# A change to a kernel

A Trainium2 kernel in raw Bass. Each change is traced through the code before it is run; then its result is given, and at the end why.

## The inputs

From the reference program:

~~~python
D_MODEL = 1024
BATCH = 1
SEQ = 512
DEPTH = 1
SSD_EXPAND = 2
D_INNER = SSD_EXPAND * D_MODEL
SSD_HEAD_DIM = 64
SSD_HEADS = D_INNER // SSD_HEAD_DIM
SSD_GROUPS = 8
SSD_STATE = 128
SSD_CONV = 5
SSD_CHUNK = 128
CONV_DIM = D_INNER + 2 * SSD_GROUPS * SSD_STATE
ATTN_HEAD_DIM = 64
ATTN_Q_HEADS = D_MODEL // ATTN_HEAD_DIM
ATTN_KV_HEADS = 4
ATTN_WIDTH = ATTN_Q_HEADS * ATTN_HEAD_DIM
KV_WIDTH = ATTN_KV_HEADS * ATTN_HEAD_DIM
WINDOW = 128
BLOCK = 128
N_BUCKETS = 32
MAX_DISTANCE = 128
D_FF = 4 * D_MODEL
EPS = 1e-6
IN_SPLITS = (D_INNER, CONV_DIM, 2 * SSD_HEADS, ATTN_WIDTH, KV_WIDTH, KV_WIDTH, 2 * D_MODEL)
N_IN = sum(IN_SPLITS)
N_MEM = 256
MIX_WIDTH = D_MODEL
M_HEADS = 4
M_WIDTH = MIX_WIDTH // 2
M_DV = M_WIDTH // M_HEADS
M_DK = M_DV // 2
CONV_K = 4
CHUNK = 64
F_BIAS_LO = 3.0
F_BIAS_HI = 6.0
A_HEADS = 4
A_DV = 128
A_WIDTH = A_HEADS * A_DV
Q_LORA = 256
KV_LORA = 128
NOPE_DIM = 128
ROPE_DIM = 64
A_QK = NOPE_DIM + ROPE_DIM
ROPE_THETA = 10000.0
X_HEADS = 4
def setup_inputs(seed=0):
    out = dict(first_inputs(seed))
    for name, value in second_inputs(seed + 1).items():
        if name != "x":
            out[name + "_2"] = value
    return out
def setup_inputs(seed=0):
    import zlib
    import numpy as np
    out = dict(_drawn_inputs(seed))
    spreads = {}
    factors = {'d_skip': 2.787,
     'attn_sink': 8.0,
     'norm_mix_g_2': 4.614,
     'conv_b_2': 7.895,
     'b_igate_2': 64.0,
     'm_out_g_2': 8.0,
     'cq_norm_g_2': 8.0,
     'ckv_norm_g_2': 6.325,
     'qk_norm_q_2': 8.0,
     'qk_norm_k_2': 8.0,
     'a_out_g_2': 7.409,
     'norm_x_g_2': 8.0,
     'norm_mem_g_2': 8.0,
     'xq_norm_g_2': 8.0,
     'xk_norm_g_2': 8.0,
     'norm_ffn_g_2': 4.51}
    for name, (base, spread) in spreads.items():
        noise = np.random.default_rng([zlib.crc32(name.encode()), seed]).standard_normal(out[name].shape)
        drawn = base * np.exp(spread * noise) if base else spread * noise
        out[name] = __import__('jax').numpy.asarray(drawn.astype(out[name].dtype))
    for name, factor in factors.items():
        out[name] = (out[name] * factor).astype(out[name].dtype)
    return out
~~~

## The kernel

This version passes the check below. Parts that the changes do not touch are left out, as marked.

~~~python
from contextlib import ExitStack
import numpy as np
import concourse.bass as bass
from concourse import mybir
F32 = mybir.dt.float32
F32R = mybir.dt.float32r
I32 = mybir.dt.int32
ALU = mybir.AluOpType
ACT = mybir.ActivationFunctionType
AX = mybir.AxisListType
P = 128
S = 512
T = S // P
D = 1024
DB = D // P
EPS = 1e-6
NEG = -1e30
D_INNER, GROUPS, STATE, HEADS, HD = 2048, 8, 128, 32, 64
R = HEADS // GROUPS
# ... lines 20 to 28 left out
BUCKETS, WINDOW = 32, 128
D_FF = 4 * D
M_HEADS, M_DV, M_DK = 4, 128, 64
CONV2 = 4
IF0, CQ0, CKV0, KR0, IN2 = 1536, 1544, 1800, 1928, 1992
A_HEADS, NOPE, ROPE, A_DV = 4, 128, 64, 128
A_QK = NOPE + ROPE
X_HEADS, X_HD, N_MEM = 4, 128, 256
ARENA = 10240
PIECES = 4
def build_program(nc, io, out):
    ctx = ExitStack()
    with ctx:
        def sb(name, shape, dt=F32):
            return ctx.enter_context(nc.sbuf_tensor(name, shape, dt))
        semaphores = {}
        def sem(name):
            if name not in semaphores:
                semaphores[name] = ctx.enter_context(nc.semaphore(name))
            return semaphores[name]
        raw = sb("w_raw", [P, 2, 2048])
        w_hi = sb("w_hi", [P, 2, 2048], F32R)
        w_lo = sb("w_lo", [P, 2, 2048], F32R)
        h_hi = sb("h_hi", [P, DB, S], F32R)
        h_lo = sb("h_lo", [P, DB, S], F32R)
        with nc.sbuf_tensor("a_free_hi", [P, 16, S], F32) as a_free_hi, nc.sbuf_tensor("a_free_lo", [P, 16, S], F32) as a_free_lo:
# ... lines 55 to 59 left out
        banks = [ctx.enter_context(nc.psum_tensor(f"bank{i}", [P, 512], F32)) for i in range(8)]
        ident = sb("ident", [P, P])
        m_le = sb("m_le", [P, P])
        m_ge = sb("m_ge", [P, P])
        m_gt = sb("m_gt", [P, P], F32R)
# ... lines 65 to 71 stand in the diff
        small = sb("small", [P, 128])
        ones = one[:].broadcast_to([P, P])
# ... lines 74 to 76 left out
        def A(off, n):
            return arena[:, off:off + n]
        xa = xT[:].rearrange("p b s -> p (b s)")
        col_at = {}
        col_loads = []
        ncol = 0
# ... lines 83 to 89 left out
        def colv(name, i=0, n=1, p0=0, p1=P):
            c = col_at[name] + i
            return cols[p0:p1, c:c + n]
# ... lines 93 to 115 left out
        column("ffn", blocks_of(io["norm_ffn_g_2"][0]), 8)
        column("qn", io["qk_norm_q_2"][:, 0:NOPE], 1)
# ... lines 118 to 126 stand in the diff
        col_at["d_skip"] = ncol
        wide_loads.append((ncol, 32, io["d_skip"][0]))
        ncol += 32
        col_at["dt_bias"] = ncol
        wide_loads.append((ncol, 64, io["dt_bias"][0].rearrange("d h -> (d h)")))
        ncol += 64
# ... lines 133 to 138 stand in the diff
        col_at["pos"] = ncol
        ncol += T
# ... lines 141 to 145 left out
        col_turned = sem("col_turned")
        def col_tile_rows(i):
# ... lines 148 to 154 stand in the diff
                mm = pe.transpose(bank[:, (i - first) * P:(i - first) * P + n], col_in[0:n, i, :], ident[0:n, 0:n])
            mm.then_inc(col_turned, 1)
# ... lines 157 to 162 left out
        def cols_sync(sp, loads, loaded):
# ... lines 164 to 171 stand in the diff
        class Linear:
            made = []
            panels = blocks = 0
# ... lines 175 to 180 stand in the diff
                Linear.made.append(self)
# ... lines 182 to 184 left out
        w_in2 = rows_of(io["w_in_2"][0])
        def column_panels(w, c0, n, width=256):
# ... lines 187 to 199 left out
        L_ssd = []
# ... lines 201 to 204 left out
        L_gate_ssd = Linear(4, DB, 256, [0, 128], column_panels(w_in, GATE0, 4))
# ... lines 206 to 219 left out
        def mlp_linears(w1, w2):
# ... lines 221 to 224 left out
                            tall(w2, half * 16, D)))
# ... lines 226 to 242 stand in the diff
        wo_x = rows_of(io["wo_x_2"][0])
        L_ox = Linear(2, 4, 512, [0, 128, 256, 384], column_panels(wo_x, 0, 2, 512))
        L_mlp.append(mlp_linears(io["w_ff1_2"][0], io["w_ff2_2"][0]))
        raw_landed = [sem("raw_landed0"), sem("raw_landed1")]
        split_hi = sem("split_hi")
        split_ready = sem("split_ready")
        acc_ready = sem("acc_ready")
        acc_free = sem("acc_free")
        const_loaded = sem("const_loaded")
# ... lines 252 to 261 left out
        def landed_at(panel):
            return 16 * sum(L.parts * len([i for i in range(L.n) if L.p0 + i <= panel and (panel - L.p0 - i) % 2 == 0])
                            for L in Linear.made)
        def last_block(panel):
            for L in Linear.made:
                if L.p0 <= panel < L.p0 + L.n:
                    return L.b0 + (panel - L.p0 + 1) * L.nb
            raise ValueError(panel)
# ... lines 270 to 276 left out
        def dve_link(ins):
            steps["dve"] += 1
            ins.then_inc(dve_steps, 1)
            nc.vector.wait_ge(dve_steps, steps["dve"])
        def counted(semaphore, before):
            return lambda k: (semaphore, before + k + 1)
        def pe_panel(pe, L, i, j0, X, koff=0, ntok=S, only=None, ready=None, ks=None):
# ... lines 284 to 306 left out
        def pe_panel_rows(pe, L, i, X, ready, koff=0):
# ... lines 308 to 313 left out
            for k in range(L.kb):
                pe.wait_ge(*ready(k))
                for blk, off in blocks:
                    c = k * L.w + off
                    wh, wl = w_hi[:, slot, c:c + P], w_lo[:, slot, c:c + P]
                    for n, (a, b) in enumerate(((wh, xh), (wh, xl), (wl, xh))):
                        mm = pe.matmul(banks[blk % 4][:], a, b[:, koff + k, :], start=(k == 0 and n == 0), stop=(k == L.kb - 1 and n == 2))
                    if k == L.kb - 1:
                        mm.then_inc(acc_ready, 1)
        def pe_panel_with_root(pe, L, i):
            pe_panel(pe, L, i, i, h_x, only=0)
            root_sum_pe(pe)
# ... lines 326 to 334 stand in the diff
                    continue
                blk = L.b0 + i * L.nb + j
                pe.wait_ge(acc_free, blk - 3)
# ... lines 338 to 346 stand in the diff
            body = 4 // L.nb if L.nb < 4 else 1
# ... lines 348 to 355 left out
        def acc(L, b, p0=0, p1=P, n=S):
            return banks[(L.b0 + b) % 4][p0:p1, 0:n]
        warmed = sem("warmed")
        preloads = {"n": 0}
        def preload(act, func):
            if preloads["n"]:
                act.wait_ge(warmed, preloads["n"])
            preloads["n"] += 1
            act.activation(warm[:], one[:], func).then_inc(warmed, 1)
        h_x = (h_hi, h_lo)
        a_x = (a_hi, a_lo)
# ... lines 367 to 369 left out
        def pe_to_features(pe, src, tiles, nb, ring=banks[4:8], ready=None, first=0):
# ... lines 371 to 380 left out
        def act_to_features(act, dst, d0, nb, gain, tiles, ring=banks[4:8], first=0):
            for b in range(first, nb):
                n = tp_n["act"]
                tp_n["act"] += 1
                act.wait_ge(tp_ready, n + 1)
                scale = gain(b) if gain else 1.0
                act.activation(dst[0][:, d0 + b, 0:tiles * P], ring[b % len(ring)][:, 0:tiles * P], ACT.Copy,
                               scale=scale).then_inc(tp_hi, 1)
        def dve_to_features(dve, dst, d0, nb, gain, tiles, ring=banks[4:8], first=0):
# ... lines 390 to 404 left out
        ss, var, rstd = small[:, 0:16], small[:, 16:32], small[:, 32:48]
        def act_row_stats(act, pieces, n, landed=None):
# ... lines 407 to 415 left out
        def dve_row_stats(dve, n, width, per=1):
# ... lines 417 to 430 left out
        nx_sq, nx_acc, nx_sum, nx_root, nx_hi, nx_lo, nx_add = (sem(f"nx_{k}") for k in ("sq", "acc", "sum", "root", "hi", "lo", "add"))
        NSQ, NACC = [A(8192, 512), A(8704, 512)], A(9216, 512)
        nx_inverse, nx_row, nx_post = sem("nx_diag"), sem("nx_row"), sem("nx_post")
        nstat, NROW = small[:, 104:104 + T], banks[5]
# ... lines 435 to 486 left out
        RROW = NORM_ROW["mix2"]
        def unscaled_act(act, gain, ready, dst=h_x, slow=False):
# ... lines 489 to 500 left out
        def unscaled_dve(dve, gain, b, dst=h_x):
# ... lines 502 to 630 left out
        def softplus_tail(dve, e, u, lnu, d1, m, out_lp):
            dve_link(dve.tensor_scalar(d1, u, -1.0, None, ALU.add))
            dve_link(dve.tensor_scalar(m, d1, 0.0, None, ALU.is_equal))
            dve_link(dve.tensor_tensor(d1, d1, m, ALU.add))
            dve_link(dve.reciprocal(d1, d1))
            dve_link(dve.tensor_tensor(d1, d1, lnu, ALU.mult))
            dve_link(dve.tensor_tensor(d1, d1, m, ALU.add))
            dve_link(dve.tensor_tensor(out_lp, d1, e, ALU.mult))
# ... lines 639 to 883 left out
        gn_sum, gn_mean, gn_sqrt, gn_root = (sem(f"gn_{k}") for k in ("sum", "mean", "sqrt", "root"))
# ... lines 885 to 924 left out
        def ssd_stage_pe(pe):
# ... lines 926 to 941 left out
            for b in range(6, DB):
# ... lines 943 to 954 stand in the diff
                conv_center_act(act, 0, b)
# ... lines 956 to 1438 left out
        def split_act(act, src, d, n=S):
            sp_n["act"] += 1
            act.activation(a_hi[:, d, 0:n], src, ACT.Copy).then_inc(sp_hi, 1)
        def split_dve(dve, src, d, n=S):
            sp_n["dve"] += 1
            dve.wait_ge(sp_hi, sp_n["dve"])
            dve.tensor_tensor(a_lo[:, d, 0:n], src, a_hi[:, d, 0:n].bitcast(F32), ALU.subtract).then_inc(sp_lo, 1)
        def flat(t, b0, n):
            return t[:, b0:b0 + n, :].rearrange("p b s -> p (b s)")
        QM = A(0, 1024).rearrange("p (b s) -> p b s", b=2)
# ... lines 1449 to 1458 stand in the diff
        EWS = [EW, flat(a_free_hi, 8, 3)]
# ... lines 1460 to 1464 left out
        CQT = A(7444, 1024).rearrange("p (t f) -> p t f", t=T)
        CKT = A(8468, 768).rearrange("p (t f) -> p t f", t=T)
# ... lines 1467 to 1469 left out
        QT = [flat(t, 0, 3)[:, 768 * i:768 * (i + 1)] for t in (a_free_hi, a_free_lo) for i in range(2)]
# ... lines 1471 to 1476 stand in the diff
        OA = A(0, 2048).rearrange("p (t f) -> p t f", t=T)
# ... lines 1478 to 1485 stand in the diff
            a, k, c = (A(2048 + 128 * i, 128) for i in range(3))
# ... lines 1487 to 1512 left out
        def rope_gains_pool(pool):
            pool.wait_ge(lt["sin"], 3)
            pool.wait_ge(gains_loaded, 32)
            for first, c_table, s_table in ((ROPE, AK, BK), (0, AQ, BQ)):
                g1, g2 = (m_ge[:, first + 32 * i:first + 32 * i + 32].unsqueeze(1).broadcast_to([P, T, 32]) for i in range(2))
                for dst, wave, gain in ((c_table[:, :, 0:32], COS, g1), (c_table[:, :, 32:64], COS, g2),
                                        (s_table[:, :, 0:32], SINM, g2), (s_table[:, :, 32:64], SINP, g1)):
                    pool.tensor_tensor(dst, wave, gain, ALU.mult).then_inc(lt["table"], 1)
        def rotate_dve(dve, x, other, c_table, s_table, outs):
            dve.tensor_tensor(other[:, :, 0:32], x[:, :, 32:64], s_table[:, :, 0:32], ALU.mult)
            dve_link(dve.tensor_tensor(other[:, :, 32:64], x[:, :, 0:32], s_table[:, :, 32:64], ALU.mult))
            dve_link(dve.tensor_tensor(x, x, c_table, ALU.mult))
# ... lines 1525 to 1543 stand in the diff
                    ins.then_inc(ml["conv"], 1)
# ... lines 1545 to 1618 stand in the diff
        def q_block_act(act, i):
            t, j = i // 2, i % 2
            bank = acc(L_uq, i, 0, P, 384)
            act.wait_ge(acc_ready, L_uq.b0 + i + 1)
# ... lines 1623 to 1637 left out
            dve.tensor_reduce(lstat[:, c + 4:c + 6], sq[:, :, NOPE:A_QK], AX.X, ALU.add).then_inc(lt["red"], 1)
        def q_norm_dve(dve, t):
# ... lines 1640 to 1647 left out
            tables = (w[:, t:t + 1, :].broadcast_to([P, A_HEADS, ROPE]) for w in (AQ, BQ))
# ... lines 1649 to 1669 stand in the diff
        def k_norm_dve(dve):
            dve.wait_ge(lt["root"], T + 2)
# ... lines 1672 to 1675 left out
                dve.tensor_tensor(k, k, r, ALU.mult).then_inc(lt["kn"], 1)
# ... lines 1677 to 1705 left out
        def up_pe(pe, L, i, k0, width):
            t, j = i // 2, i % 2
            blk = L.b0 + i
            tok = slice(t * P, (t + 1) * P)
            pe.wait_ge(acc_free, blk - 3)
            for k in range(L.kb):
                c = k * L.w + j * width
                wh, wl = (w[:, L.p0 % 2, c:c + width] for w in (w_hi, w_lo))
                for n, (a, b) in enumerate(((a_hi, wh), (a_lo, wh), (a_hi, wl))):
                    mm = pe.matmul(banks[blk % 4][:, 0:width], a[:, k0 + k, tok], b, start=(k == 0 and n == 0), stop=(k == L.kb - 1 and n == 2))
            mm.then_inc(acc_ready, 1)
# ... lines 1717 to 1736 stand in the diff
            pe_to_features(pe, CKT, T, 1, banks[6:7])
            pe.wait_ge(lt["kr"], 1)
            for t in range(T):
                mm = pe.transpose(banks[7][:, t * P:(t + 1) * P], KR2[:, t, :], ident[:])
            mm.then_inc(lt["kr"], 1)
# ... lines 1742 to 1748 stand in the diff
            pe.wait_ge(split_ready, L_uq.p0 + 1)
# ... lines 1750 to 1752 left out
            pe.wait_ge(split_ready, L_ukv.p0 + 1)
            for i in range(2 * T):
                up_pe(pe, L_ukv, i, 10, 512)
# ... lines 1756 to 1765 stand in the diff
                for bs in range(T):
# ... lines 1767 to 1778 left out
                for bj in range(T):
# ... lines 1780 to 1786 left out
                    mm.then_inc(ml["num"], 1)
        def mlstm_bc_pe(pe, h):
            if h:
# ... lines 1790 to 1796 stand in the diff
            dve.tensor_tensor(MDIAG[h % 2].rearrange(blocks, t=T), banks[7][:].rearrange(blocks, t=T),
                              MMASK.unsqueeze(1).broadcast_to([P, T, P]), ALU.add).then_inc(ml["arg"], 1)
        def mlstm_exp_act(act, h):
            act.wait_ge(ml["arg"], h + 1)
            if h >= 2:
                act.wait_ge(ml["num"], 4 * (h - 1))
            for bs in range(T):
                c, n, g = EOFF[bs], S - bs * P, GCOL[:, bs, h:h + 1]
                ins = act.activation(EWS[h % 2][:, c:c + P], MDIAG[h % 2][:, bs * P:(bs + 1) * P], ACT.Exp, bias=g)
                if n > P:
# ... lines 1807 to 1829 stand in the diff
                    act.wait_ge(ml["pe"], 1)
                    act.activation(GCOL, banks[6][:, 0:16].rearrange("p (t h) -> p t h", t=T), ACT.Copy)
                    act.activation(NCOL, banks[6][:, 16:32].rearrange("p (t h) -> p t h", t=T), ACT.Copy).then_inc(ml["act"], 1)
                if i >= 3 and i % 2:
# ... lines 1834 to 1849 stand in the diff
                else:
# ... lines 1851 to 1855 left out
            act.drain().then_inc(ml["ss"], 1)
            act.wait_ge(ml["ss"], 1)
            act.activation(rstd[:, 0:16], ss[:, 0:16], ACT.Sqrt, scale=1.0 / M_DV, bias=eps_col).then_inc(ml["root"], 1)
        def mlstm_dve(dve):
# ... lines 1860 to 1867 stand in the diff
            for i in range(2 * T):
                q_sums_dve(dve, i)
                if i >= 3 and i % 2:
# ... lines 1871 to 1877 stand in the diff
            mlstm_arg_dve(dve, 0)
# ... lines 1879 to 1973 left out
        def sums_pe(pe, col, squares, p0=0, tiles=T):
# ... lines 1975 to 1988 left out
        def scale_dve(dve, n, outs, p0=0, tiles=T):
# ... lines 1990 to 1994 left out
        XVT = A(2048, 1024).rearrange("p (h s) -> p h s", h=4)
        XK = A(4096, 1024).rearrange("p (h s) -> p h s", h=4)
# ... lines 1997 to 2091 left out
        def _(sp):
            cols_sync(sp, first_cols, first_cols_loaded)
            for L in Linear.made:
# ... lines 2095 to 2097 left out
                def load(i, j0):
                    idx = L.p0 + i
                    slot = (L.p0 + j0) % 2
# ... lines 2101 to 2107 stand in the diff
                            n = L.w // 2
                            sp.dma_start(dst[:, :, half * n:(half + 1) * n], src).then_inc(raw_landed[slot], 16)
# ... lines 2110 to 2117 left out
        def _(pool):
# ... lines 2119 to 2133 left out
            def beside(panel):
                for make, g, c in masks_before.get(panel, ()):
                    make(pool, g, c)
                if panel == L_out2.p0:
                    memory_pool(pool)
# ... lines 2139 to 2145 stand in the diff
                    beside(idx)
                pool.wait_ge(raw_landed[slot], landed)
# ... lines 2148 to 2157 stand in the diff
                for k in range(PIECES):
                    part = slice(k * n, (k + 1) * n)
                    if not by_act:
                        pool.wait_ge(split_hi, high * PIECES + (k + 1))
                    ins = pool.tensor_tensor(w_lo[:, slot, part], raw[:, slot, part], w_hi[:, slot, part].bitcast(F32), ALU.subtract)
                ins.then_inc(split_ready, 1)
            for L in Linear.made:
                size = L.kb * L.w
                def split_panel(i):
                    idx = L.p0 + i
# ... lines 2168 to 2265 left out
    nb = BUCKETS // 2
# ... lines 2267 to 2274 left out
def kernel(**inputs):
# ... lines 2276 to 2278 left out
    arrays, io = {}, {}
    for name, a in {**inputs, **constants()}.items():
        a = np.ascontiguousarray(a)
        arrays[f"in_{name}"] = a
        io[name] = nc.dram_tensor(f"in_{name}", a.shape, mybir.dt.from_np(a.dtype), kind="ExternalInput").ap()
# ... lines 2284 to 2287 left out
~~~

## The check

Each version is built for the chip and then run in the instruction-level simulator with its race detector on. The run must end, and the outputs must be finite and agree with the reference within bounds. A version can fail by a data race, a semaphore race, a deadlock, NaN or inf, wrong values, a read of memory that it has not written, or a refusal by the build. The simulator fills memory that was never written with NaN and refuses most reads of bytes that still belong to an earlier tile. The race detector takes semaphore waits and drains, with what follows from them, as order. Queue order serves between TensorE's matmuls and transposes, except in the row-tile case below; on another engine it does not order a compute instruction's write after an earlier compute instruction's read, whatever the distance. It also counts as data races, when nothing orders them, two engines on one PSUM bank and 32-partition quadrant, reads included; two matmuls from different row tiles of one tiling mode into one bank and quadrant; and two Pool instructions in which different Q7 cores both read or both write the same 16 partitions, the cores being counted from each operand's start partition. A wait on an engine's compute instruction covers its earlier compute instructions. Most reads of SBUF or PSUM bytes last written under another tensor's name are refused, padding included.

## Change 1, to the kernel above

~~~diff
--- before.py
+++ after.py
@@ -65,7 +65,7 @@
         m_lt = sb("m_lt", [P, P], F32R)
         one = sb("one", [P, 1])
         cmask = sb("cmask", [P, S])
-        cols = sb("cols", [P, 620])
+        cols = sb("cols", [P, 624])
         table = sb("rel_table", [P, 16])
         warm = sb("warm", [P, 1])
         lstat = sb("latent_stats", [P, 64])
@@ -118,9 +118,6 @@
         column("kn", io["qk_norm_k_2"][:, 0:NOPE], 1)
         col_rows = ncol
         ncol = (ncol // P + 1) * P
-        col_at["ib"], col_at["fb"] = ncol, ncol + 1
-        part_loads = [(0, ncol, io["b_igate_2"].rearrange("o h -> h o")), (0, ncol + 1, io["b_fgate_2"].rearrange("o h -> h o"))]
-        ncol += 2
         col_at["sink"] = ncol
         wide_loads = [(ncol, 16, io["attn_sink"][0])]
         ncol += 16
@@ -133,6 +130,9 @@
         col_at["a_log"] = ncol
         wide_loads.append((ncol, 64, io["a_log"][0].rearrange("d h -> (d h)")))
         ncol += 64
+        col_at["if_bias"] = ncol
+        wide_loads += [(ncol, M_HEADS, io["b_igate_2"][0]), (ncol + M_HEADS, M_HEADS, io["b_fgate_2"][0])]
+        ncol += 2 * M_HEADS
         col_at["inv"] = ncol
         wide_loads.append((ncol, 32, io["rope_inv"]))
         ncol += 32
@@ -148,7 +148,7 @@
             return max(c + n for c, n, _ in col_loads if c // P == i) - i * P
         first_cols = [load for load in col_loads if load[0] < P]
         later_cols = [load for load in col_loads if load[0] >= P]
-        n_const_loads = len(later_cols) + len(part_loads) + len(wide_loads)
+        n_const_loads = len(later_cols) + len(wide_loads)
         def cols_pe(pe, first, last, bank):
             for i in range(first, last):
                 n = col_tile_rows(i)
@@ -164,8 +164,6 @@
             for c, n, ap in loads:
                 sp.dma_start(col_in[c % P:c % P + n, c // P, :], ap).then_inc(loaded, 16)
         def wide_sync(sp):
-            for p0, c, ap in part_loads:
-                sp.dma_start(cols[p0:p0 + ap.shape[0], c:c + 1], ap).then_inc(const_loaded, 16)
             for c, n, ap in wide_loads:
                 sp.dma_start(cols[:, c:c + n], ap.partition_broadcast(P)).then_inc(const_loaded, 16)
         first_cols_loaded, cols_ready = sem("first_cols_loaded"), sem("cols_ready")
@@ -175,6 +173,7 @@
             def __init__(self, n, kb, w, offs, src):
                 self.n, self.kb, self.w, self.offs, self.src = n, kb, w, offs, src
                 self.parts = 1
+                self.pieces = None
                 self.p0, self.b0, self.nb = Linear.panels, Linear.blocks, len(offs)
                 Linear.panels += n
                 Linear.blocks += n * len(offs)
@@ -226,17 +225,19 @@
             return out
         L_mlp = [mlp_linears(io["w_mlp_in"][0], io["w_mlp_out"][0])]
         L_u = Linear(2, DB, 256, [0, 128], column_panels(w_in2, 0, 2))
-        L_if = Linear(1, DB, P, [0], lambda i: [w_in2[:, :, c:c + 64] for c in (IF0, IF0 + M_HEADS)])
         L_cq = Linear(1, DB, 256, [0, 128], lambda i: w_in2[:, :, CQ0:CQ0 + 256])
-        L_ckv = Linear(1, DB, 192, [0, 64], lambda i: w_in2[:, :, CKV0:IN2])
-        L_qk = Linear(1, M_HEADS, P, [0] * M_HEADS, lambda i: [io[w][0].rearrange("h p e -> p h e") for w in ("wq_m_2", "wk_m_2")])
+        L_if = Linear(1, DB, P, [0], lambda i: w_in2[:, :, IF0:IF0 + P])
+        L_low = Linear(1, DB, 256, [0] * (T // 2 + M_HEADS), None)
+        LOW_W, QK0 = 192, DB * 192
+        L_low.parts = 3
+        L_low.pieces = [(0, DB, LOW_W, 0, LOW_W, w_in2[:, :, CKV0:IN2])]
+        for n, w in enumerate(("wq_m_2", "wk_m_2")):
+            L_low.pieces.append((QK0, M_HEADS, P, n * 64, 64, io[w][0].rearrange("h p e -> p h e")))
         L_v = Linear(2, DB, 256, [0, 128], column_panels(w_in2, 512, 2))
         L_uq = Linear(1, 2, 768, [0] * 2 * T, lambda i: rows_of(io["w_uq_2"][0]))
         L_gate_m = [Linear(1, DB, 256, [0, 128], column_panels(w_in2, 1024, 1))]
         L_ukv = Linear(1, 1, 1024, [0] * 2 * T, lambda i: rows_of(io["w_ukv_2"][0]))
         L_gate_m.append(Linear(1, DB, 256, [0, 128], column_panels(w_in2, 1280, 1)))
-        for L in (L_if, L_qk):
-            L.parts = 2
         L_out2 = full(io["w_out_2"][0], D)
         L_kvx = full(io["wkv_x_2"][0], D)
         L_qx = full(io["wq_x_2"][0], 512)
@@ -326,9 +327,10 @@
             pe_panel(pe, L, i, i, h_x, only=1, ks=range(0, 4))
             root_row_pe(pe)
             pe_panel(pe, L, i, i, h_x, only=1, ks=range(4, DB))
-        def pe_panel_tokens(pe, L, i, j0, X, only=None):
+        def pe_panel_tokens(pe, L, i, j0, X, only=None, width=None):
             xh, xl = X
             slot = (L.p0 + j0) % 2
+            width = width or L.w
             pe.wait_ge(split_ready, L.p0 + i + 1)
             for j in range(T // 2):
                 if only is not None and j != only:
@@ -338,9 +340,9 @@
                 for t in range(2):
                     tok = slice((2 * j + t) * P, (2 * j + t + 1) * P)
                     for k in range(L.kb):
-                        wh, wl = (w[:, slot, k * L.w:(k + 1) * L.w] for w in (w_hi, w_lo))
+                        wh, wl = (w[:, slot, k * width:(k + 1) * width] for w in (w_hi, w_lo))
                         for n, (a, b) in enumerate(((xh, wh), (xl, wh), (xh, wl))):
-                            mm = pe.matmul(banks[blk % 4][:, t * L.w:(t + 1) * L.w], a[:, k, tok], b,
+                            mm = pe.matmul(banks[blk % 4][:, t * width:(t + 1) * width], a[:, k, tok], b,
                                            start=(k == 0 and n == 0), stop=(k == L.kb - 1 and n == 2))
                 mm.then_inc(acc_ready, 1)
         def pe_linear(pe, L, X, koff=0, ntok=S, ready=None):
@@ -943,12 +945,12 @@
                 ssd_block_pe(pe, GROUPS, b)
             pe.wait_ge(y_done, 4 * GROUPS)
             gnorm_pe(pe, GROUPS - 1)
-        HIGH_FIRST, HIGH_END = L_ssd[1][1].p0, L_gate_ssd.p0
+        HIGH_BY_ACT = list(range(L_ssd[1][1].p0, L_gate_ssd.p0)) + [L_low.p0, L_v.p0, L_v.p0 + 1] + [L.p0 for L in L_gate_m]
         high_by_act = sem("high_by_act")
-        def split_high_act(act, L):
-            slot, size = L.p0 % 2, L.kb * L.w
-            act.wait_ge(raw_landed[slot], landed_at(L.p0))
-            act.wait_ge(acc_ready, last_block(L.p0 - 2))
+        def split_high_act(act, L, i=0):
+            slot, size = (L.p0 + i) % 2, L.kb * L.w
+            act.wait_ge(raw_landed[slot], landed_at(L.p0 + i))
+            act.wait_ge(acc_ready, last_block(L.p0 + i - 2))
             act.activation(w_hi[:, slot, 0:size], raw[:, slot, 0:size], ACT.Copy).then_inc(high_by_act, 1)
         def ssd_stage_act(act):
             for b in range(4):
@@ -1449,10 +1451,13 @@
         KM = A(1024, 1024).rearrange("p (b s) -> p b s", b=2)
         RING = [A(2048, 512), A(2560, 512)]
         EW = A(3072, 1280)
-        ROW = [r[0:4, :] for r in (a_free_hi[:, 12, :], a_free_hi[:, 15, :], EW[:, 0:512], A(4352, 512), EW[:, 512:1024], RING[0], RING[1])]
+        ROW = [r[0:4, :] for r in (EW[:, 0:512], A(4352, 512), EW[:, 512:1024], RING[0])]
+        GATE_ROWS = a_free_hi[0:2 * M_HEADS, 15, :]
+        GATES = A(9236, 32).rearrange("p (t g) -> p t g", t=T)
+        GATE_PARTS = [A(9268 + 16 * i, 16).rearrange("p (t h) -> p t h", t=T) for i in range(7)]
         VM = A(4864, T * 5 * 129).rearrange("p (t h f) -> p t h f", t=T, h=5)
         OM = A(7444, 2048).rearrange("p (t f) -> p t f", t=T)
-        CONV_IN = [a_free_hi[:, 13, :], a_free_hi[:, 14, :]]
+        CONV_IN = [a_free_hi[:, b, :] for b in (13, 14, 5, 6)]
         GCOL = small[:, 72:88].rearrange("p (t h) -> p t h", t=T)
         NCOL = small[:, 88:104].rearrange("p (t h) -> p t h", t=T)
         EOFF = (0, 512, 896, 1152)
@@ -1471,6 +1476,7 @@
         RT = [A(3072 + 256 * t, 256) for t in range(T)]
         KT = [RING[0], RING[1], a_free_lo[:, 3, :], a_free_hi[:, 15, :]]
         SQUARES = [a_free_hi[:, 3, :], a_free_hi[:, 12, :]]
+        K_SQUARES = [a_free_hi[:, b, 256 * i:256 * (i + 1)].rearrange("p (h f) -> p h f", h=2) for b in (3, 12) for i in range(2)]
         VL = flat(a_free_lo, 11, 4).rearrange("p (h t f) -> p h t f", h=A_HEADS, t=T)
         QN, KN = a_free_hi[:, 4:8, :], a_free_lo[:, 4:8, :]
         QR, KR = a_free_hi[:, 13:15, :], a_free_lo[:, 15, :]
@@ -1478,8 +1484,8 @@
         free6 = [t[:, b, :] for t in (a_free_hi, a_free_lo) for b in (8, 9, 10)]
         AMEM = free6[0:4], free6[4:6]
         MEMB = A(2048, 2048)
-        ml = {k: sem("ms_" + k) for k in ("conv", "uc", "qk", "act", "dve", "pe", "arg", "exp", "w", "num", "out", "bc", "head", "ss", "root")}
-        lt = {k: sem("lt_" + k) for k in ("ang", "sin", "table", "ss", "root", "low", "kr", "red", "qn", "k", "kn", "turn", "kept")}
+        ml = {k: sem("ms_" + k) for k in ("gates", "rows", "conv", "uc", "qk", "act", "dve", "pe", "arg", "exp", "w", "num", "out", "bc", "head", "ss", "root")}
+        lt = {k: sem("lt_" + k) for k in ("ang", "sin", "table", "ss", "root", "inverse", "low", "kr", "red", "qn", "k", "kn", "turn", "kept")}
         la = {k: sem("la_" + k) for k in ("sq", "sum", "root", "inverse", "row", "out")}
         SUM_BANK, ROW_RING = banks[4], banks[5:8]
         def rope_tables_dve(dve):
@@ -1525,19 +1531,25 @@
             for o in outs:
                 ins = dve.tensor_tensor(o, x, other, ALU.add)
             return ins
+        def conv_in_dve(dve, b):
+            dve.wait_ge(acc_ready, L_u.b0 + b + 1)
+            dve.tensor_tensor(CONV_IN[b], acc(L_u, b), RROW, ALU.mult).then_inc(acc_free, 1)
         def conv_dve2(dve):
+            conv_in_dve(dve, 0)
+            conv_in_dve(dve, 1)
+            dve.wait_ge(acc_free, L_u.b0 + 2)
             for b in range(5):
                 if b < 4:
-                    dst = RING[b % 2]
-                    src = CONV_IN[b % 2]
-                    dve.wait_ge(acc_ready, L_u.b0 + b + 1)
+                    dst, src = RING[b % 2], CONV_IN[b]
                     if b >= 2:
                         dve.wait_ge(sp_lo, b - 1)
-                    dve.tensor_tensor(src, acc(L_u, b), RROW, ALU.mult).then_inc(acc_free, 1)
-                    dve.wait_ge(acc_free, L_u.b0 + b + 1)
                     dve_link(dve.tensor_scalar(dst, src, colv(f"conv2_w{CONV2 - 1}", b), colv("conv_b2", b), ALU.mult, ALU.add))
                     for k in range(CONV2 - 1):
                         sh = CONV2 - 1 - k
+                        if b == 0 and k == CONV2 - 2:
+                            conv_in_dve(dve, 2)
+                            conv_in_dve(dve, 3)
+                            dve.wait_ge(acc_free, L_u.b0 + 4)
                         ins = dve.scalar_tensor_tensor(dst[:, sh:S], src[:, 0:S - sh], colv(f"conv2_w{k}", b), dst[:, sh:S], ALU.mult, ALU.add)
                         if k < CONV2 - 2:
                             dve_link(ins)
@@ -1545,74 +1557,85 @@
                 if b:
                     dve.wait_ge(ml["uc"], b)
                     split_dve(dve, RING[(b - 1) % 2], b - 1)
-        def conv_act2(act):
-            for b in range(4):
-                act.wait_ge(ml["conv"], b + 1)
-                act.activation(RING[b % 2], RING[b % 2], ACT.Silu).then_inc(ml["uc"], 1)
-                act.wait_ge(ml["uc"], b + 1)
-                split_act(act, RING[b % 2], b)
-        def gates_in_dve(dve):
-            i_, f_ = ROW[0], ROW[1]
-            dve.wait_ge(acc_ready, L_if.b0 + 1)
-            dve_link(dve.tensor_tensor(i_, acc(L_if, 0, 0, 4), RROW[0:4], ALU.mult))
-            dve.tensor_tensor(f_, acc(L_if, 0, 64, 68), RROW[64:68], ALU.mult).then_inc(acc_free, 1)
-            dve_link(dve.tensor_scalar(i_, i_, colv("ib", 0, 1, 0, 4), None, ALU.add))
-            dve.wait_ge(acc_free, L_if.b0 + 1)
-            dve_link(dve.tensor_scalar(f_, f_, colv("fb", 0, 1, 0, 4), None, ALU.add))
+        def conv_act2(act, b):
+            act.wait_ge(ml["conv"], b + 1)
+            act.activation(RING[b % 2], RING[b % 2], ACT.Silu).then_inc(ml["uc"], 1)
+            act.wait_ge(ml["uc"], b + 1)
+            split_act(act, RING[b % 2], b)
+        def gates_in_act(act):
+            act.wait_ge(acc_ready, L_if.b0 + 1)
+            act.activation(GATE_ROWS, acc(L_if, 0, 0, 2 * M_HEADS), ACT.Copy).then_inc(acc_free, 1)
         def gates_dve(dve):
-            i_, f_, r2, r3, r4, r5, m = ROW
-            dve.scalar_tensor_tensor(r2, f_, -1.0, f_, ALU.mult, ALU.min).then_inc(ml["dve"], 1)
+            r2, e, u, lnu, d1, m, lf = GATE_PARTS
+            f = GATES[:, :, M_HEADS:2 * M_HEADS]
+            dve.wait_ge(ml["gates"], 1)
+            for t in range(T):
+                ins = dve.scalar_tensor_tensor(GATES[:, t, :], banks[4][:, 8 * t:8 * t + 8], nstat[:, t:t + 1], colv("if_bias", 0, 8), ALU.mult, ALU.add)
+            dve_link(ins)
+            dve.scalar_tensor_tensor(r2, f, -1.0, f, ALU.mult, ALU.min).then_inc(ml["dve"], 1)
             dve.wait_ge(ml["act"], 1)
-            dve.tensor_scalar(r4, r3, 1.0, None, ALU.add).then_inc(ml["dve"], 1)
+            dve.tensor_scalar(u, e, 1.0, None, ALU.add).then_inc(ml["dve"], 1)
             dve.wait_ge(ml["dve"], 2)
             dve.wait_ge(ml["act"], 2)
-            softplus_tail(dve, r3, r4, r5, r2, m, r3)
-            dve_link(dve.scalar_tensor_tensor(f_, f_, 0.0, r3, ALU.min, ALU.subtract))
+            softplus_tail(dve, e, u, lnu, d1, m, e)
+            dve.scalar_tensor_tensor(lf, f, 0.0, e, ALU.min, ALU.subtract).then_inc(ml["dve"], 1)
+        def gate_rows_dve(dve):
+            r2, r3, r4, r5 = ROW
+            dve.wait_ge(ml["rows"], 1)
             zero = cmask[0:4, 0:1].broadcast_to([4, S])
-            dve_link(dve.tensor_tensor_scan(r4, f_, zero, 0.0, ALU.add, ALU.add))
-            dve_link(dve.tensor_tensor(r2, i_, r4, ALU.subtract))
+            dve_link(dve.tensor_tensor_scan(r4, banks[5][0:4, :], zero, 0.0, ALU.add, ALU.add))
+            dve_link(dve.tensor_tensor(r2, banks[6][0:4, :], r4, ALU.subtract))
             dve_link(dve.tensor_tensor_scan(r3, r2, r2, 0.0, ALU.max, ALU.max))
             dve_link(dve.tensor_tensor(r5, r4, r3, ALU.add))
             dve_link(dve.tensor_scalar(r3, r3, -1.0, None, ALU.mult))
             dve.drain().then_inc(ml["dve"], 1)
         def gates_act(act):
+            r2, e, u, lnu = GATE_PARTS[0:4]
             act.wait_ge(ml["dve"], 1)
-            act.activation(ROW[3], ROW[2], ACT.Exp).then_inc(ml["act"], 1)
+            act.activation(e, r2, ACT.Exp).then_inc(ml["act"], 1)
             act.wait_ge(ml["dve"], 2)
-            act.activation(ROW[5], ROW[4], ACT.Ln).then_inc(ml["act"], 1)
-        def tokens_act(act, L, i, dst, func=ACT.Copy):
+            act.activation(lnu, u, ACT.Ln).then_inc(ml["act"], 1)
+        def tokens_act(act, L, i, dst, func=ACT.Copy, width=None, only=None):
+            width = width or L.w
             for j in range(T // 2):
+                if only is not None and j != only:
+                    continue
                 act.wait_ge(acc_ready, L.b0 + i * L.nb + j + 1)
                 for t in range(2):
                     row = 2 * j + t
                     out_ = dst(row)
-                    src = acc(L, i * L.nb + j)[:, t * L.w:(t + 1) * L.w]
+                    src = acc(L, i * L.nb + j)[:, t * width:(t + 1) * width]
                     if len(out_.shape) == 3:
                         src = src.rearrange("p (h f) -> p h f", h=out_.shape[1])
                     ins = act.activation(out_, src, func, scale=nstat[:, row:row + 1])
                 ins.then_inc(acc_free, 1)
-        def low_rank_act(act):
-            tokens_act(act, L_cq, 0, lambda t: CQT[:, t, :])
-            tokens_act(act, L_ckv, 0, lambda t: CKT[:, t, :])
-            act.wait_ge(acc_free, L_ckv.b0 + 2)
+        def cq_act(act, j):
+            tokens_act(act, L_cq, 0, lambda t: CQT[:, t, :], only=j)
+        def ckv_act(act, j):
+            tokens_act(act, L_low, 0, lambda t: CKT[:, t, :], width=LOW_W, only=j)
+        def low_rank_squares_act(act):
+            act.wait_ge(acc_free, L_low.b0 + 2)
             unused = flat(a_free_hi, 4, 4)
             for c, n, src in ((0, 256, CQT), (4, 128, CKT[:, :, 0:128]), (8, 64, CKT[:, :, 128:192])):
                 for t in range(T):
-                    w = 256 * (c + t)
-                    act.activation(unused[:, w // 2:w // 2 + n] if c else a_free_lo[:, 4 + t, 0:n], src[:, t, :], ACT.Square, accum_out=lstat[:, c + t:c + t + 1])
+                    w = 128 * (c + t)
+                    act.activation(unused[:, w:w + n] if c else a_free_lo[:, 4 + t, 0:n], src[:, t, :], ACT.Square, accum_out=lstat[:, c + t:c + t + 1])
             act.drain().then_inc(lt["ss"], 1)
             act.wait_ge(lt["ss"], 1)
             for c, n in ((0, 256), (4, 128), (8, 64)):
                 ins = act.activation(lstat[:, c:c + T], lstat[:, c:c + T], ACT.Sqrt, scale=1.0 / n, bias=eps_col)
             ins.then_inc(lt["root"], 1)
+        def low_rank_scale_act(act):
+            act.wait_ge(lt["inverse"], 1)
+            for t in range(T):
+                act.activation(CQT[:, t, :], CQT[:, t, :], ACT.Copy, scale=lstat[:, t:t + 1])
+            for t in range(T):
+                ins = act.activation(CKT[:, t, 0:128], CKT[:, t, 0:128], ACT.Copy, scale=lstat[:, 4 + t:5 + t])
+            ins.then_inc(lt["low"], 1)
         def low_rank_dve(dve):
             dve.wait_ge(lt["root"], 1)
-            dve_link(dve.reciprocal(lstat[:, 0:12], lstat[:, 0:12]))
-            for t in range(T):
-                dve.tensor_scalar(CQT[:, t, :], CQT[:, t, :], lstat[:, t:t + 1], None, ALU.mult)
-            for t in range(T):
-                ins = dve.tensor_scalar(CKT[:, t, 0:128], CKT[:, t, 0:128], lstat[:, 4 + t:5 + t], None, ALU.mult)
-            ins.then_inc(lt["low"], 1)
+            dve.reciprocal(lstat[:, 0:12], lstat[:, 0:12]).then_inc(lt["inverse"], 1)
+            dve.wait_ge(lt["inverse"], 1)
             dve_link(dve.tensor_tensor(KX, CKT[:, :, 128:192], lstat[:, 8:12].unsqueeze(2).broadcast_to([P, T, ROPE]), ALU.mult))
             dve.wait_ge(lt["table"], 8)
             rotate_dve(dve, KX, TURNED[1], AK, BK, [KR2[:, :, 0:64], KR2[:, :, 64:128]]).then_inc(lt["kr"], 1)
@@ -1649,21 +1672,17 @@
             rotate_dve(dve, TURNED[0], TURNED[1], *tables, [RT[t].rearrange("p (h f) -> p h f", h=A_HEADS)]).then_inc(lt["qn"], 1)
         def k_block_act(act, i):
             t, j = i // 2, i % 2
-            k = acc(L_ukv, i).rearrange("p (h f) -> p h f", h=2)[:, :, 0:NOPE]
+            kv = acc(L_ukv, i).rearrange("p (h f) -> p h f", h=2)
             act.wait_ge(acc_ready, L_ukv.b0 + i + 1)
-            act.activation(KT[t][:, j * 256:(j + 1) * 256].rearrange("p (h f) -> p h f", h=2), k, ACT.Copy)
-            act.wait_ge(lt["red"], 2 * T + i - 1)
-            act.activation(SQUARES[i % 2][:, 0:256].rearrange("p (h f) -> p h f", h=2), k, ACT.Square).then_inc(lt["k"], 1)
-        def v_block_dve(dve, i):
-            t, j = i // 2, i % 2
-            dve.wait_ge(lt["k"], i + 1)
-            v = acc(L_ukv, i).rearrange("p (h f) -> p h f", h=2)[:, :, NOPE:256]
-            dve.tensor_copy(VL[:, 2 * j:2 * j + 2, t, :], v).then_inc(acc_free, 1)
+            act.activation(KT[t][:, j * 256:(j + 1) * 256].rearrange("p (h f) -> p h f", h=2), kv[:, :, 0:NOPE], ACT.Copy)
+            act.activation(VL[:, 2 * j:2 * j + 2, t, :], kv[:, :, NOPE:256], ACT.Copy)
+            act.wait_ge(lt["red"], 2 * T + max(i - 3, 0))
+            act.activation(K_SQUARES[i % 4], kv[:, :, 0:NOPE], ACT.Square).then_inc(acc_free, 1)
         def k_sums_dve(dve, i):
             t, j = i // 2, i % 2
             c = 44 + 4 * t + 2 * j
-            sq = SQUARES[i % 2][:, 0:256].rearrange("p (h f) -> p h f", h=2)
-            dve.tensor_reduce(lstat[:, c:c + 2], sq, AX.X, ALU.add).then_inc(lt["red"], 1)
+            dve.wait_ge(acc_free, L_ukv.b0 + i + 1)
+            dve.tensor_reduce(lstat[:, c:c + 2], K_SQUARES[i % 4], AX.X, ALU.add).then_inc(lt["red"], 1)
         def k_root_act(act):
             act.wait_ge(lt["red"], 4 * T)
             act.activation(lstat[:, 44:60], lstat[:, 44:60], ACT.Sqrt, scale=1.0 / NOPE, bias=eps_col).then_inc(lt["root"], 1)
@@ -1717,20 +1736,31 @@
         def mlstm_pe(pe):
             pe_panel_rows(pe, L_u, 0, h_x, normed("mix2"))
             pe_panel_with_root(pe, L_u, 1)
+            pe_panel_tokens(pe, L_cq, 0, 0, h_x)
             pe_panel(pe, L_if, 0, 0, h_x)
-            pe_panel_tokens(pe, L_cq, 0, 0, h_x)
-            pe_panel_tokens(pe, L_ckv, 0, 0, h_x)
+            pe_panel_tokens(pe, L_low, 0, 0, h_x, only=0, width=LOW_W)
+            pe.wait_ge(acc_free, L_if.b0 + 1)
+            for t in range(T):
+                mm = pe.transpose(banks[4][:, 8 * t:8 * t + 8], GATE_ROWS[:, t * P:(t + 1) * P], ident[0:8, 0:8])
+            mm.then_inc(ml["gates"], 1)
+            pe_panel_tokens(pe, L_low, 0, 0, h_x, only=1, width=LOW_W)
             pe.wait_ge(sp_lo, 4)
-            pe.wait_ge(split_ready, L_qk.p0 + 1)
             for h in range(M_HEADS):
-                blk = L_qk.b0 + h
+                blk = L_low.b0 + T // 2 + h
                 pe.wait_ge(acc_free, blk - 3)
-                slot, c = L_qk.p0 % 2, h * P
+                slot, c = L_low.p0 % 2, QK0 + h * P
                 for n, (a, b) in enumerate(((w_hi, a_hi), (w_hi, a_lo), (w_lo, a_hi))):
                     mm = pe.matmul(banks[blk % 4][:], a[:, slot, c:c + P], b[:, h, :], start=(n == 0), stop=(n == 2))
                 mm.then_inc(acc_ready, 1)
-            pe_panel_tokens(pe, L_v, 0, 0, h_x)
+            pe_panel_tokens(pe, L_v, 0, 0, h_x, only=0)
+            pe.wait_ge(ml["dve"], 3)
+            for bank, part in ((banks[5], GATE_PARTS[6]), (banks[6], GATES[:, :, 0:M_HEADS])):
+                for t in range(T):
+                    mm = pe.transpose(bank[0:M_HEADS, t * P:(t + 1) * P], part[:, t, :], ident[:])
+            mm.then_inc(ml["rows"], 1)
+            pe_panel_tokens(pe, L_v, 0, 0, h_x, only=1)
             pe_panel_tokens(pe, L_v, 1, 1, h_x, only=0)
+            pe.wait_ge(ml["dve"], 4)
             pe.wait_ge(lt["low"], 1)
             low = tp_n["pe"]
             pe_to_features(pe, CQT, T, 2, banks[4:6])
@@ -1742,7 +1772,7 @@
             pe_panel_tokens(pe, L_v, 1, 1, h_x, only=1)
             pe.wait_ge(tp_free, low + 3)
             pe.wait_ge(ml["act"], 3)
-            for r, c in ((2, 0), (4, 16)):
+            for r, c in ((0, 0), (2, 16)):
                 for t in range(T):
                     mm = pe.transpose(banks[6][:, c + t * 4:c + t * 4 + 4], ROW[r][:, t * P:(t + 1) * P], ident[0:4, 0:4])
             mm.then_inc(ml["pe"], 1)
@@ -1756,10 +1786,11 @@
             pe.wait_ge(ml["act"], 4)
             for f in range(6):
                 turn_pe(pe, f)
-            pe_panel_tokens(pe, L_gate_m[1], 0, 0, h_x)
+            pe_panel_tokens(pe, L_gate_m[1], 0, 0, h_x, only=0)
+            mlstm_bc_pe(pe, 0)
+            pe_panel_tokens(pe, L_gate_m[1], 0, 0, h_x, only=1)
             for f in range(6, 10):
                 turn_pe(pe, f)
-            mlstm_bc_pe(pe, 0)
             pe.wait_ge(acc_free, L_gate_m[1].b0 + 2)
             for h in range(M_HEADS):
                 p0 = 64 * (h % 2)
@@ -1790,7 +1821,7 @@
                 pe.wait_ge(ml["exp"], 4 * h)
             else:
                 pe.wait_ge(lt["kept"], 4)
-            pe.matmul(banks[7][:], ident[0:4, h:h + 1].broadcast_to([4, P]), ROW[3], start=True, stop=True).then_inc(ml["bc"], 1)
+            pe.matmul(banks[7][:], ident[0:4, h:h + 1].broadcast_to([4, P]), ROW[1], start=True, stop=True).then_inc(ml["bc"], 1)
         def mlstm_arg_dve(dve, h):
             dve.wait_ge(ml["bc"], h + 1)
             blocks = "p (t f) -> p t f"
@@ -1807,23 +1838,38 @@
                     ins = act.activation(EWS[h % 2][:, c + P:c + n], banks[7][:, (bs + 1) * P:S], ACT.Exp, bias=g)
                 ins.then_inc(ml["exp"], 1)
         def mlstm_act(act):
-            conv_act2(act)
+            conv_act2(act, 0)
+            cq_act(act, 0)
+            conv_act2(act, 1)
+            cq_act(act, 1)
+            split_high_act(act, L_low)
+            conv_act2(act, 2)
+            gates_in_act(act)
+            split_high_act(act, L_v, 0)
+            ckv_act(act, 0)
+            conv_act2(act, 3)
             gates_act(act)
-            low_rank_act(act)
+            ckv_act(act, 1)
+            low_rank_squares_act(act)
             for h in range(M_HEADS):
-                act.wait_ge(acc_ready, L_qk.b0 + h + 1)
+                act.wait_ge(acc_ready, L_low.b0 + T // 2 + h + 1)
                 p0 = 64 * (h % 2)
-                act.activation(QM[p0:p0 + 64, h // 2, :], acc(L_qk, h, 0, 64), ACT.Copy)
-                act.activation(KM[p0:p0 + 64, h // 2, :], acc(L_qk, h, 64, P), ACT.Copy).then_inc(acc_free, 1)
+                act.activation(QM[p0:p0 + 64, h // 2, :], acc(L_low, T // 2 + h, 0, 64), ACT.Copy)
+                act.activation(KM[p0:p0 + 64, h // 2, :], acc(L_low, T // 2 + h, 64, P), ACT.Copy).then_inc(acc_free, 1)
+            split_high_act(act, L_v, 1)
+            low_rank_scale_act(act)
             for i in range(2):
-                if i:
-                    act_to_features(act, a_x, 8, 2, lambda b: colv("cq", b), T, banks[4:6])
-                    act_to_features(act, a_x, 10, 1, lambda b: colv("ckv"), T, banks[6:7])
-                    act.wait_ge(lt["kr"], 2)
-                    act.activation(KR, banks[7][:], ACT.Copy)
-                tokens_act(act, L_v, i, lambda t: VM[:, t, 2 * i + 1:2 * i + 3, 0:128])
-            act.wait_ge(ml["dve"], 3)
-            act.activation(ROW[4], ROW[5], ACT.Exp, scale=-1.0).then_inc(ml["act"], 1)
+                for j in range(2):
+                    if i and j:
+                        act_to_features(act, a_x, 8, 2, lambda b: colv("cq", b), T, banks[4:6])
+                        act_to_features(act, a_x, 10, 1, lambda b: colv("ckv"), T, banks[6:7])
+                        act.wait_ge(lt["kr"], 2)
+                        act.activation(KR, banks[7][:], ACT.Copy)
+                    tokens_act(act, L_v, i, lambda t: VM[:, t, 2 * i + 1:2 * i + 3, 0:128], only=j)
+                if i == 0:
+                    act.wait_ge(ml["dve"], 4)
+                    act.activation(ROW[2], ROW[3], ACT.Exp, scale=-1.0).then_inc(ml["act"], 1)
+            split_high_act(act, L_gate_m[0])
             for i in range(2 * T):
                 q_block_act(act, i)
                 if i == 0:
@@ -1834,16 +1880,19 @@
                     q_root_act(act, (i - 3) // 2)
             q_root_act(act, T - 1)
             tokens_act(act, L_gate_m[0], 0, lambda t: OM[:, t, 0:256], ACT.Sigmoid)
+            split_high_act(act, L_gate_m[1])
             for i in range(2 * T):
                 k_block_act(act, i)
             for f in range(6):
                 turned_act(act, f)
             k_root_act(act)
-            tokens_act(act, L_gate_m[1], 0, lambda t: OM[:, t, 256:512], ACT.Sigmoid)
+            tokens_act(act, L_gate_m[1], 0, lambda t: OM[:, t, 256:512], ACT.Sigmoid, only=0)
+            preload(act, ACT.Exp)
+            mlstm_exp_act(act, 0)
+            tokens_act(act, L_gate_m[1], 0, lambda t: OM[:, t, 256:512], ACT.Sigmoid, only=1)
             preload(act, ACT.Exp)
             for f in range(6, 10):
                 turned_act(act, f)
-            mlstm_exp_act(act, 0)
             for h in range(M_HEADS):
                 if h + 1 < M_HEADS:
                     mlstm_exp_act(act, h + 1)
@@ -1860,8 +1909,8 @@
             ones_v = VM[:, :, :, 128:129]
             dve.memset(ones_v, 1.0)
             conv_dve2(dve)
-            gates_in_dve(dve)
             gates_dve(dve)
+            gate_rows_dve(dve)
             low_rank_dve(dve)
             dve_to_features(dve, a_x, 8, 2, lambda b: colv("cq", b), T, banks[4:6])
             dve_to_features(dve, a_x, 10, 1, lambda b: colv("ckv"), T, banks[6:7])
@@ -1871,7 +1920,6 @@
                     q_norm_dve(dve, (i - 3) // 2)
             q_norm_dve(dve, T - 1)
             for i in range(2 * T):
-                v_block_dve(dve, i)
                 k_sums_dve(dve, i)
             k_norm_dve(dve)
             dve_link(dve.tensor_scalar(MMASK, m_gt[:].bitcast(F32), NEG, None, ALU.mult))
@@ -2101,7 +2149,11 @@
                     if not isinstance(idx, int) or idx >= 2:
                         sp.wait_ge(split_ready, idx - 1)
                     dst = raw[:, slot, 0:L.kb * L.w].rearrange("p (k n) -> p k n", k=L.kb)
-                    if L.parts == 1:
+                    if L.pieces:
+                        for at, k, width, c, n, src in L.pieces:
+                            part = raw[:, slot, at:at + k * width].rearrange("p (k n) -> p k n", k=k)[:, :, c:c + n]
+                            sp.dma_start(part, src).then_inc(raw_landed[slot], 16)
+                    elif L.parts == 1:
                         sp.dma_start(dst, L.src(i)).then_inc(raw_landed[slot], 16)
                     else:
                         for half, src in enumerate(L.src(i)):
@@ -2139,7 +2191,7 @@
                 for n, first in enumerate((L_mlp[0][0][0], L_u)):
                     if panel == first.p0 + 2:
                         post_pool(pool, n)
-                if panel == L_u.p0 + 2:
+                if panel == L_if.p0:
                     rope_gains_pool(pool)
             def split(idx, slot, size, landed, free):
                 if isinstance(idx, int):
@@ -2148,10 +2200,10 @@
                 if free is not None:
                     pool.wait_ge(acc_ready, free)
                 n = size // PIECES
-                by_act = isinstance(idx, int) and HIGH_FIRST <= idx < HIGH_END
+                by_act = idx in HIGH_BY_ACT if isinstance(idx, int) else False
                 if by_act:
-                    pool.wait_ge(high_by_act, idx - HIGH_FIRST + 1)
-                high = idx if isinstance(idx, int) and idx < HIGH_FIRST else idx - (HIGH_END - HIGH_FIRST)
+                    pool.wait_ge(high_by_act, HIGH_BY_ACT.index(idx) + 1)
+                high = idx - sum(p < (idx if isinstance(idx, int) else L.p0) for p in HIGH_BY_ACT)
                 for k in range(0 if by_act else PIECES):
                     part = slice(k * n, (k + 1) * n)
                     pool.tensor_tensor(w_hi[:, slot, part], raw[:, slot, part], one[:].broadcast_to([P, n]), ALU.mult).then_inc(split_hi, 1)
~~~

### Trace

1. Hunks in order.
- `cols` goes from 620 to 624 columns; `ib`/`fb` part loads go, and `if_bias` adds 8 broadcast columns.
- `L_cq` and `L_if` swap. `L_ckv` and `L_qk` merge into `L_low` (three DMA pieces).
- `pe_panel_tokens` gains `width`.
- `HIGH_BY_ACT` adds five panels whose high half ACT makes.
- `ROW` shrinks to four. New: `GATE_ROWS`, `GATES`, `GATE_PARTS`, `CONV_IN` blocks 5 and 6, `K_SQUARES`.
- The convolution frees its banks early; gates are computed by token, using banks 4, 5, 6.
- ACT takes the low-rank scaling and the V copies, and frees L_ukv's blocks.
- PE, ACT and DVE orders change, with bc(0) and exp(0) ahead of turns 6 to 9.
- SP loads pieces; Pool moves `rope_gains_pool` and recounts `high`.

2. Constants. Columns change by -2 and +8, so +6, while the tensor grows by 4. From a base that is a multiple of 128, the printed later groups total 16+32+64+64+8+32+4 = 220; base 384 gives 604. Lines 141 to 145 are left out, so the slack cannot be formed fully. `n_const_loads` drops `part_loads` and counts the two new wide loads. SBUF growth is small.

3. Numbering. Let U be L_u's first panel and B its first block. Panels: cq U+2, if U+3, low U+4, v U+5 and U+6, uq U+7, gate0 U+8, ukv U+9, gate1 U+10. Blocks: u B..B+3, cq B+4 and B+5, if B+6, low B+7..B+12, v B+13..B+16, uq from B+17, gate0 B+25, ukv B+27, gate1 B+35. `L_low` has nb = 2+4 = 6, so `last_block(U+4)` is B+13.

4. `L_low` data. Piece 0 fills 8*192 = 1536 elements. Pieces 1 and 2 fill `QK0` = 1536 to 2048 as four rows of 128, in columns 0:64 and 64:128. Total 2048 = kb*w, so all of raw is written before the split. `parts = 3` makes `landed_at` count 48, matching three increments of 16. The PE reads width 192, two tiles to 384 columns of one bank, then `QK0 + h*P`. The second tile's start clears bits after the first sum is complete. The Trainium skill's PSUM page says bits, not data, are cleared. It closes.

5. Can mixed engines confuse `acc_free`? DVE frees B..B+3; ACT frees cq. The ACT's `cq_act(act, 0)` follows `conv_act2(act, 0)`, which waits `ml["conv"]` 1. That increment is on the last tap of b=0, after `dve.wait_ge(acc_free, L_u.b0 + 4)`. So all four DVE increments precede ACT's first. Then cq, gates, ckv, q/k and V are freed by ACT in block order. Each count has one meaning.

6. Convolution buffers. `CONV_IN[2]` and `[3]` are written before the last tap of b=0 and the wait on B+4 covers them. ACT later overwrites blocks 5 and 6 as `unused`, (w=512..1471). That follows `conv_act2(act, 3)`, whose `ml["conv"]` 4 covers the last conv reads. Earlier PE reads of these blocks are covered by `acc_ready` B+3. `RING` reuse keeps `sp_lo, b - 1`. Whether the rope tables lie in blocks 5 or 6 is in left-out lines.

7. Gates. The 128 weight columns 1536:1664 are inside 1992; rows 0:8 are i then f. ACT copies them unscaled to `GATE_ROWS`; PE waits `acc_free` B+7, which is exactly that copy, then transposes [8,128] to [128,8] four times into bank 4. DVE waits `ml["gates"]`, multiplies by the token's `nstat` and adds the bias: one PSUM input, legal.
`GATES` is 9236:9268, just past CKT's end 8468+768 = 9236. `GATE_PARTS` ends at 9380. They overlap NACC, whose PE read precedes the gates, and OM, whose overlapped columns are first written by gate1's tokens far later. Every scratch part is separate and linked. `ml["dve"]` runs r2 1, u 2, lf 3, drain 4, and ACT's waits 1 and 2 fit.

8. Rows. PE waits `ml["dve"]` 3, writes bank 5 (lf) and bank 6 (i); DVE reads both after `ml["rows"]`. Could the later feature transposes overwrite banks 4 to 6 under DVE? `pe.wait_ge(ml["dve"], 4)`, the drain, stands before them. Old rows 2,3,4,5 become 0,1,2,3, and the transposes (0,0),(2,16), the exponential and `ROW[1]` in bc follow that map.

9. ACT high splits. Waits: low on B+6, v0 on B+7, v1 on B+13, gate0 on B+17, gate1 on B+27. Each is work the PE finishes without that split. ACT's program order equals the list order, so `index + 1` is right. Pool's low half waits for ACT; SP reuses raw only after `split_ready`; so raw and `w_hi` are ordered. `high` subtracts exactly the listed earlier panels, so `split_hi` counts remain dense.

10. Cycle test in the middle. PE: V0 j0 (needs acc_free B+10), waits lf, rows, V0 j1 (B+11), V1 j0 (B+12), then `ml["dve"]` 4 and `lt["low"]`. ACT frees q/k to B+13, splits v1, waits `lt["inverse"]`, scales. DVE reaches the inverse after rows, which need only V0 j0 on the PE. ACT then drains V0, makes `ml["act"]` 3, frees V1 j0, and only before V1 j1 takes the feature banks, as PE does. No cycle.

11. K and V blocks. `K_SQUARES[i % 4]`: at i=0 the wait is 8, all q sums; at i=4 it is 9, the sum of i=0; at i=7 it is 12, the sum of i=3. DVE waits `acc_free` of ukv block i+1, incremented by ACT on the square, which covers the K and V copies. The final 16 meets `k_root_act`. VL's reader on PE comes after `acc_free` of gate1's end, which covers ACT's writes.

12. The moved bc(0). PE now runs turns 0 to 5, gate1 j0, `mlstm_bc_pe(pe, 0)`, gate1 j1, turns 6 to 9. bc waits `lt["kept"]` 4. Does 4 come from the first four turns or from turns 6 to 9? `turn_pe`, `turned_act` and the MDIAG addresses are in left-out lines. In the latter case PE would wait for its own later turns. If bank 7 or the turns' sources were shared with MDIAG, exp(0) could race. The printed lines do not show either.
On the visible side: DVE's arg(0) follows `k_norm_dve`, so turns 6 to 9 have their inputs. EW is written after turns 0 to 5 have read RT, through bc and `ml["arg"]`. ACT frees gate1 j0 before exp(0) and j1 after, matching PE order. Gate1 j1 needs only `acc_free` B+33. No visible cycle.

13. Pool. `rope_gains_pool` now stands before L_if instead of before the panel U+2; `post_pool` still precedes U+2. DVE needs `lt["table"]` 8 only in `low_rank_dve`, long after L_if is split. The old `lt["k"]` increment goes together with its printed waiter `v_block_dve`.

14. Weighing. No printed line shows a fault. The riskiest access is bc(0) into bank 7 ahead of turns 6 to 9, guarded by the unchanged `pe.wait_ge(lt["kept"], 4)`, whose source is left out; a deadlock or race there is the main residual risk. For the rest, the mixed-engine freeing closes at `dve.wait_ge(acc_free, L_u.b0 + 4)` and the bank reuse at `pe.wait_ge(ml["dve"], 4)`. The forecast is a pass.

Verdict before the run: it passes the check (chance of passing: 66 in 100).

### Result

The version passed the check. It also gave the right result on a Trainium2 chip.

## Why change 1 passed

A near version failed with a semaphore race:

~~~text
SemaphoreRace: Activation (I-4222) increments semaphore 108:acc_free from 155 to 156 and is not ordered after DVE (I-7335)'s wait for it >= 155, which can be met by DVE (I-7333) (incremented it to 155) and also by this update: on hardware the wait may pass after either.
~~~

From that version to this one:

~~~diff
--- before.py
+++ after.py
@@ -1458,5 +1458,5 @@
         VM = A(4864, T * 5 * 129).rearrange("p (t h f) -> p t h f", t=T, h=5)
         OM = A(7444, 2048).rearrange("p (t f) -> p t f", t=T)
-        CONV_IN = [a_free_hi[:, 13, :], a_free_hi[:, 14, :]]
+        CONV_IN = [a_free_hi[:, b, :] for b in (13, 14, 5, 6)]
         GCOL = small[:, 72:88].rearrange("p (t h) -> p t h", t=T)
         NCOL = small[:, 88:104].rearrange("p (t h) -> p t h", t=T)
@@ -1532,17 +1532,23 @@
                 ins = dve.tensor_tensor(o, x, other, ALU.add)
             return ins
+        def conv_in_dve(dve, b):
+            dve.wait_ge(acc_ready, L_u.b0 + b + 1)
+            dve.tensor_tensor(CONV_IN[b], acc(L_u, b), RROW, ALU.mult).then_inc(acc_free, 1)
         def conv_dve2(dve):
+            conv_in_dve(dve, 0)
+            conv_in_dve(dve, 1)
+            dve.wait_ge(acc_free, L_u.b0 + 2)
             for b in range(5):
                 if b < 4:
-                    dst = RING[b % 2]
-                    src = CONV_IN[b % 2]
-                    dve.wait_ge(acc_ready, L_u.b0 + b + 1)
+                    dst, src = RING[b % 2], CONV_IN[b]
                     if b >= 2:
                         dve.wait_ge(sp_lo, b - 1)
-                    dve.tensor_tensor(src, acc(L_u, b), RROW, ALU.mult).then_inc(acc_free, 1)
-                    dve.wait_ge(acc_free, L_u.b0 + b + 1)
                     dve_link(dve.tensor_scalar(dst, src, colv(f"conv2_w{CONV2 - 1}", b), colv("conv_b2", b), ALU.mult, ALU.add))
                     for k in range(CONV2 - 1):
                         sh = CONV2 - 1 - k
+                        if b == 0 and k == CONV2 - 2:
+                            conv_in_dve(dve, 2)
+                            conv_in_dve(dve, 3)
+                            dve.wait_ge(acc_free, L_u.b0 + 4)
                         ins = dve.scalar_tensor_tensor(dst[:, sh:S], src[:, 0:S - sh], colv(f"conv2_w{k}", b), dst[:, sh:S], ALU.mult, ALU.add)
                         if k < CONV2 - 2:
~~~

`acc_free` has two incrementers, as it had before the change: DVE frees the four `L_u` blocks and ACT frees the `L_cq` blocks. The change moves ACT's `L_cq` increments into the convolution. ACT takes `cq_act(act, 0)` right after `conv_act2(act, 0)`, whose gate is `ml["conv"]` 1.

In this version DVE passes `dve.wait_ge(acc_free, L_u.b0 + 2)` at the start, and `dve.wait_ge(acc_free, L_u.b0 + 4)` before the last tap of b=0. That tap carries `ml["conv"]` 1, so every ACT increment is ordered after both waits.

In the near version the wait `dve.wait_ge(acc_free, L_u.b0 + b + 1)` sat inside the loop. For b of 1 and 2 it comes after `ml["conv"]` 1, with no order against ACT's first `L_cq` increment; for b = 3 it follows DVE's wait for `ml["uc"]` 2, which ACT gives after that increment. The message shows this: ACT's 155 to 156 is not ordered after DVE's wait for 155, which either increment can meet. Which b it was is not named; b = 1 or 2 is likely, since b = 0's wait precedes `ml["conv"]` 1 and b = 3's comes after ACT's first `L_cq` increment.

Moving all four reads ahead needs four live sources, so `CONV_IN` grows to blocks 13, 14, 5 and 6. An increment that a wait did not count, but that could meet it in place of a counted one, must be ordered after the wait or after the increments that the wait counted; the message shows a case with neither.

The trace in hindsight. The forecast was right. Step 5 decided it: it names `dve.wait_ge(acc_free, L_u.b0 + 4)` ahead of `ml["conv"]` 1 and concludes that all four DVE increments precede ACT's first, which is the order the near version lacked. Step 14 ranked bc(0) as riskier, yet listed this wait as a closing line.



Step 2 (the column base), step 6 (rope tables in blocks 5 or 6) and step 12 (`turn_pe`, the source of `lt["kept"]` 4, the MDIAG addresses) rested on left-out lines. The pass settles those doubts for the check: no overflow, race or deadlock arose. On the chip only the right result is shown.

To carry over. When a second engine's increments of a shared count move earlier, check that each wait on that count for the first engine's own increments is ordered before the first of them, or that the first of them is ordered after the increments which the wait counts; here the signal that gates it gives both.
